# A change to a kernel

A Trainium2 kernel in Tile. Each change is traced through the code before it is run; then its result is given, and at the end why.

## The inputs

From the reference program:

~~~python
D_MODEL = 1024
BATCH = 1
SEQ = 2048
DEPTH = 1
N_MIXERS = 4
D_FF = 4 * D_MODEL
RMS_EPS = 1e-6
CONV_KERNEL = 31
SHORT_CONV = 3
FOX_HEADS = 16
FOX_HEAD_DIM = D_MODEL // FOX_HEADS
Q_BLOCK = 128
GLA_HEADS = 4
GLA_DK = D_MODEL // 2
GLA_DV = D_MODEL
GLA_DK_HEAD = GLA_DK // GLA_HEADS
GLA_DV_HEAD = GLA_DV // GLA_HEADS
GLA_GATE_RANK = 16
GLA_TAU = 16.0
GLA_CHUNK = 64
kernel_name = "interleaved_conv_fox_gla_hybrid"
_drawn_inputs = setup_inputs
def setup_inputs(seed: int = 0) -> dict:
    key = jax.random.key(seed)
    ks = iter(jax.random.split(key, 40))
    f32 = jnp.float32
    def nrm(shape, scale):
        return jax.random.normal(next(ks), shape, f32) * scale
    def gain(shape):
        return 1.0 + nrm(shape, 0.05)
    nA, nB, nC, nD = (_layers_of(m) for m in range(N_MIXERS))
    D = D_MODEL
    return {
        "x": nrm((BATCH, SEQ, D), 1.0),
        "mix_norm": gain((DEPTH, D)),
        "mlp_norm": gain((DEPTH, D)),
        "mlp_w1": nrm((DEPTH, D, D_FF), D ** -0.5),
        "mlp_w2": nrm((DEPTH, D_FF, D), D_FF ** -0.5),
        "a_w_in": nrm((nA, D, 2 * D), D ** -0.5),
        "a_b_in": nrm((nA, 2 * D), 0.02),
        "a_conv_w": nrm((nA, CONV_KERNEL, D), CONV_KERNEL ** -0.5),
        "a_conv_b": nrm((nA, D), 0.02),
        "a_ln_g": gain((nA, D)),
        "a_ln_b": nrm((nA, D), 0.02),
        "a_w_out": nrm((nA, D, D), D ** -0.5),
        "a_b_out": nrm((nA, D), 0.02),
        "b_w_in": nrm((nB, D, 3 * D), D ** -0.5),
        "b_conv_w": nrm((nB, SHORT_CONV, D), SHORT_CONV ** -0.5),
        "b_w_out": nrm((nB, D, D), D ** -0.5),
        "c_w_qkv": nrm((nC, D, 3 * D), D ** -0.5),
        "c_q_norm": gain((nC, FOX_HEAD_DIM)),
        "c_k_norm": gain((nC, FOX_HEAD_DIM)),
        "c_w_f": nrm((nC, D, FOX_HEADS), 0.1 * D ** -0.5),
        "c_b_f": 2.0 + nrm((nC, FOX_HEADS), 1.0),
        "c_w_out": nrm((nC, D, D), D ** -0.5),
        "d_w_in": nrm((nD, D, 2 * GLA_DK + 2 * GLA_DV), D ** -0.5),
        "d_w_g1": nrm((nD, D, GLA_GATE_RANK), D ** -0.5),
        "d_w_g2": nrm((nD, GLA_GATE_RANK, GLA_DK), GLA_GATE_RANK ** -0.5),
        "d_b_g": nrm((nD, GLA_DK), 0.02),
        "d_o_norm": gain((nD, GLA_DV_HEAD)),
        "d_w_out": nrm((nD, GLA_DV, D), GLA_DV ** -0.5),
    }
def setup_inputs(seed=0):
    import zlib
    import numpy as np
    out = dict(_drawn_inputs(seed))
    spreads = {}
    factors = {'a_b_in': 4.834, 'a_conv_b': 2.802, 'a_ln_b': 5.095, 'a_b_out': 3.09}
    for name, (base, spread) in spreads.items():
        noise = np.random.default_rng([zlib.crc32(name.encode()), seed]).standard_normal(out[name].shape)
        drawn = base * np.exp(spread * noise) if base else spread * noise
        out[name] = __import__('jax').numpy.asarray(drawn.astype(out[name].dtype))
    for name, factor in factors.items():
        out[name] = (out[name] * factor).astype(out[name].dtype)
    return out
~~~

## The kernel

This version passes the check below.

~~~python
from contextlib import ExitStack
import numpy as np
import concourse.bass as bass
import concourse.tile as tile
from concourse import mybir
from concourse._compat import with_exitstack
from concourse.masks import make_identity
F32 = mybir.dt.float32
F32R = mybir.dt.float32r
AF = mybir.ActivationFunctionType
ALU = mybir.AluOpType
PSUM = bass.MemoryType.PSUM
P = 128
D = 1024
S = 2048
F = 4096
TAPS = 31
HALO = TAPS - 1
EPS = 1e-6
T = 512
NB = S // T
KD = D // P
NF = F // P
G = 4
NG = NF // G
HK = 4
HW_ = HALO + T + 2
V_MIX, V_BIN, V_CB, V_LG, V_LB, V_BO, V_MLP = 0, 8, 24, 32, 40, 48, 56
NV = 64
@with_exitstack
def conformer_mlp(ctx: ExitStack, tc, xT, w_in, w_out, w1, w2, vecs, conv_w, outT):
    nc = tc.nc
    pool = lambda name, **k: ctx.enter_context(tc.tile_pool(name=name, **k))
    const = pool("const", bufs=1)
    sb = pool("sb", bufs=1)
    dram = pool("dram", bufs=1, space=bass.MemoryType.DRAM)
    psp = pool("psp", bufs=5, space=PSUM)
    psc = pool("psc", bufs=2, space=PSUM)
    psl = pool("psl", bufs=1, space=PSUM)
    vec = const.tile([P, NV], F32, name="vec")
    nc.sync.dma_start(vec, vecs)
    cw = const.tile([P, KD, TAPS], F32, name="cw")
    nc.sync.dma_start(cw, conv_w)
    ident = const.tile([P, P], F32, name="ident")
    make_identity(nc, ident)
    ones = const.tile([P, P], F32, name="ones")
    nc.vector.memset(ones, 1.0)
    inv = const.tile([P, P], F32, name="inv")
    nc.vector.memset(inv, 1.0 / D)
    mhalf = const.tile([P, NB], F32, name="mhalf")
    nc.gpsimd.memset(mhalf, -0.5)
    def v(col):
        return vec[:, col : col + 1]
    def split(src, tag, bufs, eng):
        hl = sb.tile([P, 2, T], F32R, name=tag, tag=tag, bufs=bufs)
        nc.scalar.copy(hl[:, 0, :], src)
        eng.tensor_sub(hl[:, 1, :], src, hl[:, 0, :].bitcast(F32))
        return hl
    def act_split(src, eng=nc.vector):
        return split(src, "act", 2 * KD, eng)
    def hid_split(src, eng=nc.vector):
        return split(src, "hid", 2 * G, eng)
    def load_w(src, eng=nc.vector, sp=None):
        raw = sb.tile([P, T], F32, name="raw", tag="raw", bufs=4)
        nc.sync.dma_start(raw, src)
        hl = sp(raw, eng) if sp else split(raw, "w", 6, eng)
        return hl.rearrange("p s (k m) -> p s k m", m=P)
    def mm(ps, ws, xs):
        n = len(ws) * HK
        for k in range(n):
            w = ws[k // HK]
            for i, (a, b) in enumerate(((0, 0), (0, 1), (1, 0))):
                nc.tensor.matmul(
                    ps,
                    lhsT=w[:, a, k % HK, :],
                    rhs=xs[k][:, b, :],
                    start=k == 0 and i == 0,
                    stop=k == n - 1 and i == 2,
                )
    def bank():
        return psp.tile([P, T], F32, name="ps", tag="ps")
    def wide():
        return sb.tile([P, HW_], F32, name="h", tag="h", bufs=2 * KD)
    def tmp(name, ln=False):
        return sb.tile([P, T], F32, name=name, tag="lt" if ln else "t", bufs=3 if ln else 4)
    def stream(name, src, n=T):
        t = sb.tile([P, HW_], F32, name=name, tag="st", bufs=5)
        nc.sync.dma_start(t[:, :n], src)
        return t[:, :n]
    def x_tile(k, b):
        return stream("xt", xT[k * P : (k + 1) * P, b * T : (b + 1) * T])
    class Stats:
        def __init__(self, ln, eng=nc.gpsimd):
            self.ln, self.eng, self.acc = ln, eng, None
        def bank(self):
            return psl.tile([P, T], F32, name="lps", tag="lps")
        def buf(self, name):
            return sb.tile([P, T], F32, name=name, tag="lstat" if self.ln else "stat", bufs=4 if self.ln else 4)
        def add(self, k, t, eng=None):
            eng = eng or self.eng
            if k == 0:
                self.acc = t
            elif k == 1:
                out = self.buf("acc")
                eng.tensor_add(out, self.acc, t)
                self.acc = out
            else:
                eng.tensor_add(self.acc, self.acc, t)
        def add_square(self, k, t, eng=None):
            q = tmp("sq", self.ln)
            nc.scalar.activation(q, t, AF.Square)
            self.add(k, q, eng)
        def mean(self):
            with tc.high_priority():
                pm = self.bank()
                nc.tensor.matmul(pm, lhsT=inv, rhs=self.acc, start=True, stop=True)
                out = self.buf("mean")
                nc.scalar.copy(out, pm)
            return out
        def rstd(self):
            with tc.high_priority():
                pv = self.bank()
                for t in range(T // P):
                    nc.tensor.matmul(
                        pv[:, t : t + 1],
                        lhsT=self.acc[:, t * P : (t + 1) * P],
                        rhs=inv[:, 0:1],
                        start=True,
                        stop=True,
                    )
                var = sb.tile([P, T // P], F32, name="var", tag="var", bufs=2)
                nc.vector.tensor_scalar_add(var, pv[:, : T // P], EPS)
                r = sb.tile([P, T // P], F32, name="r", tag="r", bufs=2)
                nc.gpsimd.tensor_tensor(r, var, mhalf, op=ALU.pow)
                dg = self.buf("dg")
                for t in range(T // P):
                    nc.vector.tensor_scalar_mul(dg[:, t * P : (t + 1) * P], ident, r[:, t : t + 1])
                pr = self.bank()
                nc.tensor.matmul(pr, lhsT=ones, rhs=dg, start=True, stop=True)
                out = self.buf("rstd")
                nc.scalar.copy(out, pr)
            return out
    def x_kept(k, b):
        t = wide()[:, :T]
        nc.sync.dma_start(t, xT[k * P : (k + 1) * P, b * T : (b + 1) * T])
        return t
    def scaled(k, x):
        hl = sb.tile([P, 2, T], F32R, name="act", tag="act", bufs=2 * KD)
        nc.scalar.mul(hl[:, 0, :], x, v(V_MIX + k))
        nc.vector.scalar_tensor_tensor(
            hl[:, 1, :], x, v(V_MIX + k), hl[:, 0, :].bitcast(F32), ALU.mult, ALU.subtract
        )
        return hl
    def normed(k, x, rs, sp):
        xn = tmp("xn")
        nc.vector.scalar_tensor_tensor(xn, x, v(V_MIX + k), rs, ALU.mult, ALU.mult)
        return sp(xn)
    tails = [const.tile([P, HALO], F32, name=f"tail{j}") for j in range(KD)]
    spill = [[dram.tile([P, HALO + T], F32, name=f"spill{j}_{i}") for i in range(2)] for j in range(KD)]
    conv_out = [[dram.tile([P, T], F32, name=f"conv{j}_{i}") for i in range(2)] for j in range(KD)]
    def glu_weights(j, eng=nc.gpsimd, sp=None):
        return [[load_w(w_in[c, h], eng, sp) for h in range(2)] for c in (j, KD + j)]
    def glu(j, b, w, xs, rs=None):
        pa, pg = bank(), bank()
        mm(pa, w[0], xs)
        mm(pg, w[1], xs)
        sg = tmp("sg")
        if rs is None:
            nc.scalar.activation(sg, pg, AF.Sigmoid, bias=v(V_BIN + KD + j))
        else:
            nc.vector.tensor_mul(sg, pg, rs)
            nc.scalar.activation(sg, sg, AF.Sigmoid, bias=v(V_BIN + KD + j))
            ar = tmp("ar")
            nc.vector.tensor_mul(ar, pa, rs)
            pa = ar
        keep = b < 2
        h = wide() if keep else sb.tile([P, HW_], F32, name="hs", tag="st", bufs=5)
        nc.vector.scalar_tensor_tensor(h[:, HALO : HALO + T], pa, v(V_BIN + j), sg, ALU.add, ALU.mult)
        if b == 0:
            nc.gpsimd.memset(h[:, :HALO], 0.0)
        else:
            nc.scalar.copy(h[:, :HALO], tails[j])
        if b < NB - 1:
            nc.scalar.copy(tails[j], h[:, T : T + HALO])
        if not keep:
            nc.sync.dma_start(spill[j][b - 2], h[:, : HALO + T])
        return h
    def conv(j, h):
        acc = psc.tile([P, T], F32, name="cacc", tag="cacc")
        nc.vector.tensor_scalar(acc, h[:, 0:T], cw[:, j, 0:1], v(V_CB + j), ALU.mult, ALU.add)
        for k in range(1, TAPS):
            out = acc if k < TAPS - 1 else h[:, HALO : HALO + T]
            nc.vector.scalar_tensor_tensor(out, h[:, k : k + T], cw[:, j, k : k + 1], acc, ALU.mult, ALU.add)
        return h[:, HALO : HALO + T]
    def ln_tail(j, xc, rs):
        y = tmp("y", True)
        nc.vector.tensor_mul(y, xc, rs)
        s = tmp("s", True)
        nc.scalar.activation(s, y, AF.Silu, scale=v(V_LG + j), bias=v(V_LB + j))
        return act_split(s)
    def conv_kept(hs):
        st = Stats(True)
        for j in range(KD):
            st.add(j, conv(j, hs[j]))
        return st
    def ln_kept(hs, st):
        mu = st.mean()
        for j in range(KD):
            xc = hs[j][:, HALO : HALO + T]
            nc.vector.tensor_sub(xc, xc, mu)
            st.add_square(j, xc, nc.vector)
        rs = st.rstd()
        return [ln_tail(j, hs[j][:, HALO : HALO + T], rs) for j in range(KD)]
    def centred(j, i, mu):
        c = stream("c", conv_out[j][i])
        nc.vector.tensor_sub(c, c, mu)
        return c
    def conv_spilled(i):
        st = Stats(True)
        for j in range(KD):
            c = conv(j, stream("hc", spill[j][i], HALO + T))
            st.add(j, c)
            nc.sync.dma_start(conv_out[j][i], c)
        mu = st.mean()
        for j in range(KD):
            st.add_square(j, centred(j, i, mu), nc.vector)
        return mu, st.rstd()
    def ln_spilled(i, mu, rs):
        return [ln_tail(j, centred(j, i, mu), rs) for j in range(KD)]
    def project(b, ss, eng=nc.vector):
        x2 = []
        st = Stats(False)
        for m in range(KD):
            w = [load_w(w_out[m, h], eng) for h in range(2)]
            ps = bank()
            mm(ps, w, ss)
            o = sb.tile([P, HW_], F32, name="h", tag="h", bufs=2 * KD)[:, :T]
            nc.vector.scalar_tensor_tensor(o, ps, v(V_BO + m), x_tile(m, b), ALU.add, ALU.add)
            x2.append(o)
            st.add_square(m, o)
        rs = st.rstd()
        xs = []
        for m in range(KD):
            xn = tmp("xn2")
            nc.vector.scalar_tensor_tensor(xn, x2[m], v(V_MLP + m), rs, ALU.mult, ALU.mult)
            xs.append(act_split(xn))
        return x2, xs
    def mlp_up(g, xs, eng=nc.vector):
        hid = [[] for _ in xs]
        for j in range(G):
            w = [load_w(w1[g * G + j, h], eng) for h in range(2)]
            for i, x in enumerate(xs):
                ps = bank()
                mm(ps, w, x)
                r = tmp("relu")
                nc.scalar.activation(r, ps, AF.Relu)
                s = tmp("s2")
                nc.scalar.activation(s, r, AF.Square)
                hid[i].append(hid_split(s))
        return hid
    def mlp_down(g, blocks, hid, x2, eng=nc.vector):
        for m in range(KD):
            w = load_w(w2[g, m], eng)
            for i, b in enumerate(blocks):
                ps = bank()
                mm(ps, [w], hid[i])
                nc.vector.tensor_add(x2[i][m], x2[i][m], ps)
                if g == NG - 1:
                    nc.sync.dma_start(outT[m * P : (m + 1) * P, b * T : (b + 1) * T], x2[i][m])
    def mlp(g, blocks, x2, xs, eng=nc.vector):
        mlp_down(g, blocks, mlp_up(g, xs, eng), x2, eng)
    xs, hs = {b: [] for b in range(NB)}, {0: [], 1: []}
    x0, w = [], [[], []]
    for k in range(KD):
        x0.append(x_kept(k, 0))
        if k % HK == 0:
            for i in range(2):
                w[i].append(load_w(w_in[i * KD, k // HK]))
        xs[0].append(scaled(k, x0[k]))
    st = Stats(False, nc.vector)
    for k in range(KD):
        st.add_square(k, x0[k])
    rs0 = st.rstd()
    ws = [w] + [glu_weights(1, nc.gpsimd, hid_split)]
    x1 = [x_kept(k, 1) for k in range(KD)]
    hs[0].append(glu(0, 0, ws[0], xs[0], rs0))
    st = Stats(False, nc.vector)
    for k in range(KD):
        st.add_square(k, x1[k])
    rs1 = st.rstd()
    ws.append(glu_weights(2, nc.gpsimd, hid_split))
    for k in range(KD):
        xs[1].append(normed(k, x1[k], rs1, act_split))
    hs[0] += [glu(j, 0, ws[j], xs[0], rs0) for j in (1, 2)]
    hs[1] += [glu(j, 1, ws[j], xs[1]) for j in range(3)]
    def late_blocks():
        st = Stats(False)
        for k in range(KD):
            yield st.add_square(k, x_tile(k, 2))
        rs = st.rstd()
        for k in range(KD):
            yield xs[2].append(normed(k, x_tile(k, 2), rs, lambda t: hid_split(t, nc.gpsimd)))
        st = Stats(False)
        for k in range(KD):
            yield st.add_square(k, x_tile(k, 3))
        rs = st.rstd()
        for k in range(KD):
            yield xs[3].append(normed(k, x_tile(k, 3), rs, lambda t: act_split(t, nc.gpsimd)))
    late = late_blocks()
    def advance(n):
        for _ in range(n):
            next(late, None)
    for j in range(3, KD):
        w = glu_weights(j)
        hs[0].append(glu(j, 0, w, xs[0], rs0))
        advance(3)
        hs[1].append(glu(j, 1, w, xs[1]))
        advance(3 if j < KD - 1 else KD)
    def glu_late(j):
        w = glu_weights(j)
        for b in (2, 3):
            glu(j, b, w, xs[b])
    for j in range(KD - 1):
        glu_late(j)
    ss = ln_kept(hs[0], conv_kept(hs[0]))
    a2, a = project(0, ss, nc.gpsimd)
    glu_late(KD - 1)
    for g in range(2):
        mlp(g, [0], [a2], [a], nc.gpsimd)
    hid = mlp_up(2, [a], nc.gpsimd)
    ss = ln_kept(hs[1], conv_kept(hs[1]))
    b2, b = project(1, ss, nc.gpsimd)
    mlp_down(2, [0], hid, [a2], nc.gpsimd)
    for g in range(3):
        mlp(g, [1], [b2], [b])
    for g in range(3, NG):
        mlp(g, [0, 1], [a2, b2], [a, b])
    st = [conv_spilled(i) for i in range(2)]
    ss = [ln_spilled(i, *st[i]) for i in range(2)]
    a2, a = project(2, ss[0])
    b2, b = project(3, ss[1])
    mlp(0, [2], [a2], [a])
    mlp(0, [3], [b2], [b])
    for g in range(1, NG):
        mlp(g, [2, 3], [a2, b2], [a, b])
def _tiles(w, group=HK):
    k, m = w.shape
    t = w.reshape(k // (group * P), group, P, m // P, P).transpose(3, 0, 2, 1, 4)
    return np.ascontiguousarray(t.reshape(m // P, k // (group * P), P, group * P))
def _cols(a):
    return a.reshape(-1, P).T
def kernel(**inputs):
    import concourse.bacc as bacc
    from concourse.bass_utils import run_bass_kernel_spmd
    a = {k: np.asarray(v) for k, v in inputs.items()}
    arrays = {
        "xT": np.ascontiguousarray(a["x"][0].T),
        "w_in": _tiles(a["a_w_in"][0]),
        "w_out": _tiles(a["a_w_out"][0]),
        "w1": _tiles(a["mlp_w1"][0]),
        "w2": np.ascontiguousarray(_tiles(a["mlp_w2"][0]).transpose(1, 0, 2, 3)),
        "vecs": np.ascontiguousarray(
            np.concatenate(
                [
                    _cols(a[n][0])
                    for n in ("mix_norm", "a_b_in", "a_conv_b", "a_ln_g", "a_ln_b", "a_b_out", "mlp_norm")
                ],
                axis=1,
            )
        ),
        "conv_w": np.ascontiguousarray(a["a_conv_w"][0].reshape(TAPS, KD, P).transpose(2, 1, 0)),
    }
    nc = bacc.Bacc("TRN2", target_bir_lowering=False, num_devices=1)
    args = [
        nc.dram_tensor(f"in_{n}", x.shape, mybir.dt.from_np(x.dtype), kind="ExternalInput").ap()
        for n, x in arrays.items()
    ]
    args.append(nc.dram_tensor("outT", (D, S), F32, kind="ExternalOutput").ap())
    with tile.TileContext(nc) as tc:
        conformer_mlp(tc, *args)
    r = run_bass_kernel_spmd(nc, [{f"in_{n}": x for n, x in arrays.items()}], core_ids=[0])
    return np.ascontiguousarray(r.results[0]["outT"].T)[None]
~~~

## The check

Each version is built for the chip and then run in the instruction-level simulator with its race detector on. The run must end, and the outputs must be finite and agree with the reference within bounds. A version can fail by a data race, a semaphore race, a deadlock, NaN or inf, wrong values, a read of memory that it has not written, or a refusal by the build. The simulator fills memory that was never written with NaN and refuses most reads of bytes that still belong to an earlier tile. Tile gives a tile its slot at its first write; tiles of one tag take their slots in the order in which the code first writes them, while other ready work may be reordered; a deadlock over slots is found when the kernel is built. The race detector takes semaphore waits and drains, with what follows from them, as order. Queue order serves between TensorE's matmuls and transposes, except in the row-tile case below; on another engine it does not order a compute instruction's write after an earlier compute instruction's read, whatever the distance. It also counts as data races, when nothing orders them, two engines on one PSUM bank and 32-partition quadrant, reads included; two matmuls from different row tiles of one tiling mode into one bank and quadrant; and two Pool instructions in which different Q7 cores both read or both write the same 16 partitions, the cores being counted from each operand's start partition. A wait on an engine's compute instruction covers its earlier compute instructions. Most reads of SBUF or PSUM bytes last written under another tensor's name are refused, padding included.

## Change 1, to the kernel above

~~~diff
--- before.py
+++ after.py
@@ -23,8 +23,9 @@
 NF = F // P
 G = 4
 NG = NF // G
-HK = 4
-HW_ = HALO + T + 2
+WAIT, GAP, LATE = 7, 9, 2
+START = ((8, 6), (18, 6))
+HT = HALO + T
 V_MIX, V_BIN, V_CB, V_LG, V_LB, V_BO, V_MLP = 0, 8, 24, 32, 40, 48, 56
 NV = 64
 @with_exitstack
@@ -43,48 +44,76 @@
     nc.sync.dma_start(cw, conv_w)
     ident = const.tile([P, P], F32, name="ident")
     make_identity(nc, ident)
-    ones = const.tile([P, P], F32, name="ones")
-    nc.vector.memset(ones, 1.0)
+    nc.vector.tensor_scalar_mul(ident, ident, float(D))
     inv = const.tile([P, P], F32, name="inv")
     nc.vector.memset(inv, 1.0 / D)
+    inv_r = const.tile([P, P], F32R, name="inv_r")
+    nc.scalar.copy(inv_r, inv)
     mhalf = const.tile([P, NB], F32, name="mhalf")
     nc.gpsimd.memset(mhalf, -0.5)
     def v(col):
         return vec[:, col : col + 1]
-    def split(src, tag, bufs, eng):
-        hl = sb.tile([P, 2, T], F32R, name=tag, tag=tag, bufs=bufs)
+    def halves(hl, src, eng):
         nc.scalar.copy(hl[:, 0, :], src)
         eng.tensor_sub(hl[:, 1, :], src, hl[:, 0, :].bitcast(F32))
+    def act_tile():
+        return sb.tile([P, 2, T], F32R, name="act", tag="act", bufs=2 * KD)
+    def hid_tile():
+        return sb.tile([P, 2, T], F32R, name="hid", tag="hid", bufs=2 * G)
+    def act_split(src, eng=nc.vector):
+        hl = act_tile()
+        halves(hl, src, eng)
         return hl
-    def act_split(src, eng=nc.vector):
-        return split(src, "act", 2 * KD, eng)
     def hid_split(src, eng=nc.vector):
-        return split(src, "hid", 2 * G, eng)
-    def load_w(src, eng=nc.vector, sp=None):
-        raw = sb.tile([P, T], F32, name="raw", tag="raw", bufs=4)
+        hl = hid_tile()
+        halves(hl, src, eng)
+        return hl
+    def raw_w():
+        return sb.tile([P, KD * P], F32, name="raw", tag="raw", bufs=2)
+    def w_tile():
+        return sb.tile([P, 2, KD * P], F32R, name="w", tag="w", bufs=3)
+    def load_w(src, eng=nc.vector):
+        raw, hl = raw_w(), w_tile()
         nc.sync.dma_start(raw, src)
-        hl = sp(raw, eng) if sp else split(raw, "w", 6, eng)
-        return hl.rearrange("p s (k m) -> p s k m", m=P)
-    def mm(ps, ws, xs):
-        n = len(ws) * HK
-        for k in range(n):
-            w = ws[k // HK]
+        halves(hl, raw, eng)
+        return lambda k, a: hl[:, a, k * P : (k + 1) * P]
+    tasks = []
+    def poll():
+        for t in list(tasks):
+            t[1] -= 1
+            while t[1] <= 0:
+                n = next(t[0], None)
+                if n is None:
+                    tasks.remove(t)
+                    break
+                t[1] = n
+    def spawn(gen):
+        tasks.append([gen, 1])
+        return tasks[-1]
+    def finish(t):
+        for _ in t[0]:
+            pass
+        if t in tasks:
+            tasks.remove(t)
+    def mm(ps, w, xs):
+        for k, x in enumerate(xs):
             for i, (a, b) in enumerate(((0, 0), (0, 1), (1, 0))):
                 nc.tensor.matmul(
                     ps,
-                    lhsT=w[:, a, k % HK, :],
-                    rhs=xs[k][:, b, :],
+                    lhsT=w(k, a),
+                    rhs=x[:, b, :],
                     start=k == 0 and i == 0,
-                    stop=k == n - 1 and i == 2,
+                    stop=k == len(xs) - 1 and i == 2,
                 )
+            poll()
     def bank():
         return psp.tile([P, T], F32, name="ps", tag="ps")
-    def wide():
-        return sb.tile([P, HW_], F32, name="h", tag="h", bufs=2 * KD)
+    def halo_tile():
+        return sb.tile([P, HT], F32, name="h", tag="h", bufs=2 * KD)
     def tmp(name, ln=False):
         return sb.tile([P, T], F32, name=name, tag="lt" if ln else "t", bufs=3 if ln else 4)
-    def stream(name, src, n=T):
-        t = sb.tile([P, HW_], F32, name=name, tag="st", bufs=5)
+    def stream(name, src, n=T, tag="st"):
+        t = sb.tile([P, HT], F32, name=name, tag=tag, bufs=3)
         nc.sync.dma_start(t[:, :n], src)
         return t[:, :n]
     def x_tile(k, b):
@@ -94,8 +123,9 @@
             self.ln, self.eng, self.acc = ln, eng, None
         def bank(self):
             return psl.tile([P, T], F32, name="lps", tag="lps")
-        def buf(self, name):
-            return sb.tile([P, T], F32, name=name, tag="lstat" if self.ln else "stat", bufs=4 if self.ln else 4)
+        def buf(self, name, dtype=F32):
+            tag, bufs = ("lstat", 3) if self.ln else ("stat", 4)
+            return sb.tile([P, T], dtype, name=name, tag=tag, bufs=bufs)
         def add(self, k, t, eng=None):
             eng = eng or self.eng
             if k == 0:
@@ -117,35 +147,53 @@
                 out = self.buf("mean")
                 nc.scalar.copy(out, pm)
             return out
-        def rstd(self):
+        def token_rstd(self):
+            pv = self.bank()
+            for t in range(T // P):
+                nc.tensor.matmul(
+                    pv[:, t : t + 1],
+                    lhsT=self.acc[:, t * P : (t + 1) * P],
+                    rhs=inv[:, 0:1],
+                    start=True,
+                    stop=True,
+                )
             with tc.high_priority():
-                pv = self.bank()
-                for t in range(T // P):
-                    nc.tensor.matmul(
-                        pv[:, t : t + 1],
-                        lhsT=self.acc[:, t * P : (t + 1) * P],
-                        rhs=inv[:, 0:1],
-                        start=True,
-                        stop=True,
-                    )
                 var = sb.tile([P, T // P], F32, name="var", tag="var", bufs=2)
                 nc.vector.tensor_scalar_add(var, pv[:, : T // P], EPS)
                 r = sb.tile([P, T // P], F32, name="r", tag="r", bufs=2)
                 nc.gpsimd.tensor_tensor(r, var, mhalf, op=ALU.pow)
-                dg = self.buf("dg")
-                for t in range(T // P):
-                    nc.vector.tensor_scalar_mul(dg[:, t * P : (t + 1) * P], ident, r[:, t : t + 1])
-                pr = self.bank()
-                nc.tensor.matmul(pr, lhsT=ones, rhs=dg, start=True, stop=True)
+                rr = sb.tile([P, 2, T // P], F32R, name="rr", tag="rr", bufs=2)
+                nc.vector.tensor_copy(rr[:, 0, :], r)
+                nc.vector.tensor_sub(rr[:, 1, :], r, rr[:, 0, :].bitcast(F32))
+                dg = []
+                for i in range(2):
+                    dg.append(self.buf("dg", F32R))
+                    for t in range(T // P):
+                        half = rr[:, i, t : t + 1].bitcast(F32)
+                        nc.vector.tensor_scalar_mul(dg[i][:, t * P : (t + 1) * P], ident, half)
+            return dg
+        def spread(self, dg):
+            pr = self.bank()
+            for i in range(2):
+                nc.tensor.matmul(pr, lhsT=inv_r, rhs=dg[i], start=i == 0, stop=i == 1)
+            with tc.high_priority():
                 out = self.buf("rstd")
                 nc.scalar.copy(out, pr)
             return out
+        def rstd(self):
+            with tc.high_priority():
+                return self.spread(self.token_rstd())
+        def rstd_later(self, wait, gap):
+            yield wait
+            dg = self.token_rstd()
+            yield gap
+            return self.spread(dg)
     def x_kept(k, b):
-        t = wide()[:, :T]
+        t = halo_tile()[:, :T]
         nc.sync.dma_start(t, xT[k * P : (k + 1) * P, b * T : (b + 1) * T])
         return t
     def scaled(k, x):
-        hl = sb.tile([P, 2, T], F32R, name="act", tag="act", bufs=2 * KD)
+        hl = act_tile()
         nc.scalar.mul(hl[:, 0, :], x, v(V_MIX + k))
         nc.vector.scalar_tensor_tensor(
             hl[:, 1, :], x, v(V_MIX + k), hl[:, 0, :].bitcast(F32), ALU.mult, ALU.subtract
@@ -158,12 +206,22 @@
     tails = [const.tile([P, HALO], F32, name=f"tail{j}") for j in range(KD)]
     spill = [[dram.tile([P, HALO + T], F32, name=f"spill{j}_{i}") for i in range(2)] for j in range(KD)]
     conv_out = [[dram.tile([P, T], F32, name=f"conv{j}_{i}") for i in range(2)] for j in range(KD)]
-    def glu_weights(j, eng=nc.gpsimd, sp=None):
-        return [[load_w(w_in[c, h], eng, sp) for h in range(2)] for c in (j, KD + j)]
-    def glu(j, b, w, xs, rs=None):
+    def glu_weights(j, eng=nc.gpsimd):
+        return [load_w(w_in[c], eng) for c in (j, KD + j)]
+    def glu_weights_early(j, eng):
+        out = []
+        for c in (j, KD + j):
+            raw = raw_w()
+            nc.sync.dma_start(raw, w_in[c])
+            hl = [hid_split(raw[:, h * T : (h + 1) * T], eng) for h in range(2)]
+            out.append(lambda k, a, hl=hl: hl[k // 4][:, a, k % 4 * P : (k % 4 + 1) * P])
+        return out
+    def glu_mm(w, xs):
         pa, pg = bank(), bank()
         mm(pa, w[0], xs)
         mm(pg, w[1], xs)
+        return pa, pg
+    def glu(j, b, pa, pg, rs=None):
         sg = tmp("sg")
         if rs is None:
             nc.scalar.activation(sg, pg, AF.Sigmoid, bias=v(V_BIN + KD + j))
@@ -174,7 +232,7 @@
             nc.vector.tensor_mul(ar, pa, rs)
             pa = ar
         keep = b < 2
-        h = wide() if keep else sb.tile([P, HW_], F32, name="hs", tag="st", bufs=5)
+        h = halo_tile() if keep else sb.tile([P, HT], F32, name="hs", tag="st", bufs=3)
         nc.vector.scalar_tensor_tensor(h[:, HALO : HALO + T], pa, v(V_BIN + j), sg, ALU.add, ALU.mult)
         if b == 0:
             nc.gpsimd.memset(h[:, :HALO], 0.0)
@@ -192,12 +250,12 @@
             out = acc if k < TAPS - 1 else h[:, HALO : HALO + T]
             nc.vector.scalar_tensor_tensor(out, h[:, k : k + T], cw[:, j, k : k + 1], acc, ALU.mult, ALU.add)
         return h[:, HALO : HALO + T]
-    def ln_tail(j, xc, rs):
+    def normalised(j, xc, rs):
         y = tmp("y", True)
         nc.vector.tensor_mul(y, xc, rs)
         s = tmp("s", True)
         nc.scalar.activation(s, y, AF.Silu, scale=v(V_LG + j), bias=v(V_LB + j))
-        return act_split(s)
+        return s
     def conv_kept(hs):
         st = Stats(True)
         for j in range(KD):
@@ -210,45 +268,48 @@
             nc.vector.tensor_sub(xc, xc, mu)
             st.add_square(j, xc, nc.vector)
         rs = st.rstd()
-        return [ln_tail(j, hs[j][:, HALO : HALO + T], rs) for j in range(KD)]
-    def centred(j, i, mu):
-        c = stream("c", conv_out[j][i])
-        nc.vector.tensor_sub(c, c, mu)
-        return c
-    def conv_spilled(i):
+        return [act_split(normalised(j, hs[j][:, HALO : HALO + T], rs)) for j in range(KD)]
+    def ln_spilled(i):
         st = Stats(True)
         for j in range(KD):
-            c = conv(j, stream("hc", spill[j][i], HALO + T))
+            c = conv(j, stream("hc", spill[j][i], HT, "hc"))
             st.add(j, c)
             nc.sync.dma_start(conv_out[j][i], c)
         mu = st.mean()
         for j in range(KD):
-            st.add_square(j, centred(j, i, mu), nc.vector)
-        return mu, st.rstd()
-    def ln_spilled(i, mu, rs):
-        return [ln_tail(j, centred(j, i, mu), rs) for j in range(KD)]
+            c = stream("c", conv_out[j][i], tag="hc")
+            nc.vector.tensor_sub(c, c, mu)
+            st.add_square(j, c, nc.vector)
+            nc.sync.dma_start(conv_out[j][i], c)
+        rs = st.rstd()
+        for j in range(KD):
+            s = normalised(j, stream("xc", conv_out[j][i], tag="hc"), rs)
+            nc.sync.dma_start(conv_out[j][i], s)
+    def fetch(i):
+        return [act_split(stream("s", conv_out[j][i])) for j in range(KD)]
     def project(b, ss, eng=nc.vector):
-        x2 = []
+        x2, xs = [], []
         st = Stats(False)
         for m in range(KD):
-            w = [load_w(w_out[m, h], eng) for h in range(2)]
+            w = load_w(w_out[m], eng)
             ps = bank()
             mm(ps, w, ss)
-            o = sb.tile([P, HW_], F32, name="h", tag="h", bufs=2 * KD)[:, :T]
+            o = halo_tile()[:, :T]
             nc.vector.scalar_tensor_tensor(o, ps, v(V_BO + m), x_tile(m, b), ALU.add, ALU.add)
             x2.append(o)
             st.add_square(m, o)
-        rs = st.rstd()
-        xs = []
-        for m in range(KD):
-            xn = tmp("xn2")
-            nc.vector.scalar_tensor_tensor(xn, x2[m], v(V_MLP + m), rs, ALU.mult, ALU.mult)
-            xs.append(act_split(xn))
-        return x2, xs
+        def norm():
+            rs = yield from st.rstd_later(WAIT, GAP)
+            for m in range(KD):
+                xn = tmp("xn2")
+                nc.vector.scalar_tensor_tensor(xn, x2[m], v(V_MLP + m), rs, ALU.mult, ALU.mult)
+                xs.append(act_split(xn))
+                yield 1
+        return x2, xs, spawn(norm())
     def mlp_up(g, xs, eng=nc.vector):
         hid = [[] for _ in xs]
         for j in range(G):
-            w = [load_w(w1[g * G + j, h], eng) for h in range(2)]
+            w = load_w(w1[g * G + j], eng)
             for i, x in enumerate(xs):
                 ps = bank()
                 mm(ps, w, x)
@@ -260,93 +321,106 @@
         return hid
     def mlp_down(g, blocks, hid, x2, eng=nc.vector):
         for m in range(KD):
-            w = load_w(w2[g, m], eng)
+            if m % 2 == 0:
+                w = load_w(w2[g, m // 2], eng)
             for i, b in enumerate(blocks):
                 ps = bank()
-                mm(ps, [w], hid[i])
+                mm(ps, lambda k, a: w(m % 2 * G + k, a), hid[i])
                 nc.vector.tensor_add(x2[i][m], x2[i][m], ps)
                 if g == NG - 1:
                     nc.sync.dma_start(outT[m * P : (m + 1) * P, b * T : (b + 1) * T], x2[i][m])
     def mlp(g, blocks, x2, xs, eng=nc.vector):
         mlp_down(g, blocks, mlp_up(g, xs, eng), x2, eng)
     xs, hs = {b: [] for b in range(NB)}, {0: [], 1: []}
-    x0, w = [], [[], []]
+    raws, first = [raw_w(), raw_w()], [w_tile(), w_tile()]
+    x0 = []
     for k in range(KD):
         x0.append(x_kept(k, 0))
-        if k % HK == 0:
+        if k % 4 == 0:
             for i in range(2):
-                w[i].append(load_w(w_in[i * KD, k // HK]))
+                part = slice(k * P, (k + 4) * P)
+                nc.sync.dma_start(raws[i][:, part], w_in[i * KD][:, part])
+                halves(first[i][:, :, part], raws[i][:, part], nc.vector)
         xs[0].append(scaled(k, x0[k]))
-    st = Stats(False, nc.vector)
-    for k in range(KD):
-        st.add_square(k, x0[k])
-    rs0 = st.rstd()
-    ws = [w] + [glu_weights(1, nc.gpsimd, hid_split)]
+    ws = [[lambda k, a, hl=hl: hl[:, a, k * P : (k + 1) * P] for hl in first]]
+    def start(b, x, out):
+        st = Stats(False, nc.vector)
+        for k in range(KD):
+            st.add_square(k, x[k])
+        rs = yield from st.rstd_later(*START[b])
+        out.append(rs)
+        if b:
+            for k in range(KD):
+                xs[b].append(normed(k, x[k], rs, act_split))
+                yield 1
+    rs0 = []
+    t0 = spawn(start(0, x0, rs0))
+    poll()
+    ws.append(glu_weights_early(1, nc.vector))
     x1 = [x_kept(k, 1) for k in range(KD)]
-    hs[0].append(glu(0, 0, ws[0], xs[0], rs0))
-    st = Stats(False, nc.vector)
-    for k in range(KD):
-        st.add_square(k, x1[k])
-    rs1 = st.rstd()
-    ws.append(glu_weights(2, nc.gpsimd, hid_split))
-    for k in range(KD):
-        xs[1].append(normed(k, x1[k], rs1, act_split))
-    hs[0] += [glu(j, 0, ws[j], xs[0], rs0) for j in (1, 2)]
-    hs[1] += [glu(j, 1, ws[j], xs[1]) for j in range(3)]
-    def late_blocks():
+    pss = [glu_mm(ws[0], xs[0])]
+    t1 = spawn(start(1, x1, []))
+    ws.append(glu_weights_early(2, nc.gpsimd))
+    pss.append(glu_mm(ws[1], xs[0]))
+    finish(t0)
+    hs[0] += [glu(j, 0, *pss[j], rs0[0]) for j in range(2)]
+    hs[0].append(glu(2, 0, *glu_mm(ws[2], xs[0]), rs0[0]))
+    finish(t1)
+    hs[1] += [glu(j, 1, *glu_mm(ws[j], xs[1])) for j in range(3)]
+    def late(b, sp):
         st = Stats(False)
         for k in range(KD):
-            yield st.add_square(k, x_tile(k, 2))
-        rs = st.rstd()
+            st.add_square(k, x_tile(k, b))
+            yield LATE
+        rs = yield from st.rstd_later(WAIT, GAP)
         for k in range(KD):
-            yield xs[2].append(normed(k, x_tile(k, 2), rs, lambda t: hid_split(t, nc.gpsimd)))
-        st = Stats(False)
-        for k in range(KD):
-            yield st.add_square(k, x_tile(k, 3))
-        rs = st.rstd()
-        for k in range(KD):
-            yield xs[3].append(normed(k, x_tile(k, 3), rs, lambda t: act_split(t, nc.gpsimd)))
-    late = late_blocks()
-    def advance(n):
-        for _ in range(n):
-            next(late, None)
+            xs[b].append(normed(k, x_tile(k, b), rs, lambda t: sp(t, nc.gpsimd)))
+            yield LATE
+    t2 = spawn(late(2, hid_split))
     for j in range(3, KD):
         w = glu_weights(j)
-        hs[0].append(glu(j, 0, w, xs[0], rs0))
-        advance(3)
-        hs[1].append(glu(j, 1, w, xs[1]))
-        advance(3 if j < KD - 1 else KD)
+        hs[0].append(glu(j, 0, *glu_mm(w, xs[0]), rs0[0]))
+        if j == 6:
+            finish(t2)
+            t3 = spawn(late(3, act_split))
+        hs[1].append(glu(j, 1, *glu_mm(w, xs[1])))
+    finish(t3)
     def glu_late(j):
         w = glu_weights(j)
         for b in (2, 3):
-            glu(j, b, w, xs[b])
+            glu(j, b, *glu_mm(w, xs[b]))
     for j in range(KD - 1):
         glu_late(j)
     ss = ln_kept(hs[0], conv_kept(hs[0]))
-    a2, a = project(0, ss, nc.gpsimd)
+    a2, a, t = project(0, ss, nc.gpsimd)
     glu_late(KD - 1)
-    for g in range(2):
+    finish(t)
+    for g in range(4):
         mlp(g, [0], [a2], [a], nc.gpsimd)
-    hid = mlp_up(2, [a], nc.gpsimd)
+    hid = mlp_up(4, [a], nc.gpsimd)
     ss = ln_kept(hs[1], conv_kept(hs[1]))
-    b2, b = project(1, ss, nc.gpsimd)
-    mlp_down(2, [0], hid, [a2], nc.gpsimd)
-    for g in range(3):
-        mlp(g, [1], [b2], [b])
-    for g in range(3, NG):
+    b2, b, t = project(1, ss, nc.gpsimd)
+    mlp_down(4, [0], hid, [a2], nc.gpsimd)
+    finish(t)
+    for g in range(5):
+        mlp(g, [1], [b2], [b], nc.gpsimd if g == 0 else nc.vector)
+    for g in range(5, NG):
         mlp(g, [0, 1], [a2, b2], [a, b])
-    st = [conv_spilled(i) for i in range(2)]
-    ss = [ln_spilled(i, *st[i]) for i in range(2)]
-    a2, a = project(2, ss[0])
-    b2, b = project(3, ss[1])
-    mlp(0, [2], [a2], [a])
+    for i in range(2):
+        ln_spilled(i)
+    ss = [fetch(i) for i in range(2)]
+    a2, a, ta = project(2, ss[0])
+    b2, b, tb = project(3, ss[1])
+    finish(ta)
+    mlp(0, [2], [a2], [a], nc.gpsimd)
+    finish(tb)
     mlp(0, [3], [b2], [b])
     for g in range(1, NG):
         mlp(g, [2, 3], [a2, b2], [a, b])
-def _tiles(w, group=HK):
+def _tiles(w, group, side=1):
     k, m = w.shape
-    t = w.reshape(k // (group * P), group, P, m // P, P).transpose(3, 0, 2, 1, 4)
-    return np.ascontiguousarray(t.reshape(m // P, k // (group * P), P, group * P))
+    t = w.reshape(k // (group * P), group, P, m // (side * P), side, P).transpose(0, 3, 2, 4, 1, 5)
+    return np.ascontiguousarray(t.reshape(k // (group * P), m // (side * P), P, side * group * P))
 def _cols(a):
     return a.reshape(-1, P).T
 def kernel(**inputs):
@@ -355,10 +429,10 @@
     a = {k: np.asarray(v) for k, v in inputs.items()}
     arrays = {
         "xT": np.ascontiguousarray(a["x"][0].T),
-        "w_in": _tiles(a["a_w_in"][0]),
-        "w_out": _tiles(a["a_w_out"][0]),
-        "w1": _tiles(a["mlp_w1"][0]),
-        "w2": np.ascontiguousarray(_tiles(a["mlp_w2"][0]).transpose(1, 0, 2, 3)),
+        "w_in": _tiles(a["a_w_in"][0], KD)[0],
+        "w_out": _tiles(a["a_w_out"][0], KD)[0],
+        "w1": _tiles(a["mlp_w1"][0], KD)[0],
+        "w2": _tiles(a["mlp_w2"][0], G, 2),
         "vecs": np.ascontiguousarray(
             np.concatenate(
                 [
~~~

### Trace

1. Hunks in order.
- Constants: `HW_` (544) becomes `HT` (542); `WAIT, GAP, LATE, START` are added.
- `ident` is scaled by D in place; `ones` is removed; `inv_r` (F32R) is new.
- Tags: "raw" [P,1024] ×2, "w" [P,2,1024] ×3, "st" ×3, new "hc" ×3, "lstat" ×3. `poll/spawn/finish` interleave generators after each k of `mm`.
- `rstd` splits into `token_rstd` ("lps", "var", "r", "rr", two `dg`) and `spread` ("lps", `rstd`).
- `glu_weights_early` uses "hid"; `glu_mm` is split from `glu` ("ps" ×5).
- `ln_spilled` writes `conv_out` three times; `fetch` reads it.
- `project` defers its norm; `mlp_down` loads two m per weight tile.
- The main schedule and the host `_tiles` layouts change.

2. Layouts. With group 8, `w_in[c][p, k*P+j] = W[k*P+p, c*P+j]`, which matches `hl[:, a, k*P:(k+1)*P]`. For `w2`, the free order is (side, k, j), so chunk `m % 2 * G + k` of `w2[g, m//2]` is right; m=7, k=3 gives chunk 7 of pair 3. The early lambda sends k=5 to `hl[1]`, columns 128:256, raw columns 640:768. Correct.

3. Arithmetic. `dg[i] = D·ident·half`, and `lhsT=inv_r` holds 1/1024, so `pr` sums to hi+lo = r. `start=i == 0` opens the group once. `inv_r` is written by `nc.scalar.copy(inv_r, inv)` before use. The four `pv[:, t:t+1]` matmuls are single groups; the Trainium skill (PSUM — Partial Sum Buffer) states that a first matmul clears bits, not data. VectorE now writes F32R outputs and reads a bitcast slice as a pointer scalar; the passing `eng.tensor_sub(hl[:, 1, :], ...)` writes F32R from VectorE, and the scalar starts 4-byte aligned in SBUF. Whether the builder objects to `tensor_copy` into F32R, the Trainium skill does not say.

4. SBUF per partition, pool `sb`: act 16×4096=65536; hid 8×4096=32768; raw 8192; w 3×8192=24576; h 16×2176=34816; t 8192; lt 6144; st 3×2176=6528; hc 6528; stat 8192; lstat 6144; var, r, rr under 200. Sum about 207,800; `const` adds about 4,000. Against the passing version: st+hc 13056 against 10880 (+2176), lstat −2048, rr +64, `inv_r` replaces `ones`. Growth is about 190 bytes on a total near 211,700, with about 212,992 usable. It fits narrowly.

5. Start, by polls. `poll()` runs `start(0)`: eight squares, then `yield 8`. `glu_mm(ws[0])` gives 16 polls: poll 8 emits `token_rstd`, poll 14 `spread`, so `rs0` exists and `finish(t0)` is empty. `start(1)` begins at the first poll of `glu_mm(ws[1])`, waits 18, and its `token_rstd` lands inside `glu_mm(ws[2])`, whose polls also fill `xs[1]` before it is read.

6. Can "ps" lock? `pss` holds 4 banks; `glu_mm(ws[2])` takes the fifth and then one freed by `glu(0,0)`. That glu needs `rs0` and an "h" slot. All 16 "h" slots hold x0 and x1, but x0 is read only by `scaled` and `add_square`, which precede it, so its slots return. "hid" holds 4+4=8 early weight tiles, exactly its count.

7. Can "stat" (4) lock? Order: acc0, dg, dg, rs0, then acc1 (acc0 freed after `pv`), dg, dg (reusing the slots freed after `pr`), then rs1. At rs1: rs0 is live and acc1 is freed. Four suffice. In the j loop rs0 stays live to j=7. `late(2)`: acc, dg, dg, then rs2 in acc's slot. `late(3)` starts after `finish(t2)`: acc3, dg, then the second dg and rs3 need rs2's slot, which frees once the `normed` calls of block 2 finish. Those need "hid" slots, freed after `glu_mm(ws[j], xs[1])` for j<3. No cycle.

8. `late(3)` and "act". Its tiles need xs[0]'s slots, released after `glu_mm(w, xs[0])` at j=7. Polls after the spawn: adds at 1,3,…,15; at 17 `yield 7`; `token_rstd` at 24; `spread` at 33. j=6 block 1 gives polls 1–16, j=7 block 0 gives 17–32. The first act write is at 33, after the last xs[0] matmul is traced. Closed by that count.

9. `glu_weights` takes two "w" tiles of three; both are read for both blocks, and the next pair's second tile follows the release of an earlier one. `raws` are freed by `halves`. No lock.

10. `ln_kept` with "lstat" 3. `st.add`: acc. `mean`: mu. Then `add_square(0)` resets `self.acc` to q, and k=1 allocates acc′: three allocations, acc freed after the `pm` matmul. `token_rstd`: dg0 takes acc's slot, dg1 takes mu's (last read by `tensor_sub(xc, xc, mu)` at j=7) or acc′'s; `rstd` takes the one left. At most dg0, dg1, rstd are live. In `ln_spilled` mu now dies in the second loop, so the same count holds; rs of i=0 dies in its third loop, which uses only "hc" and "lt".

11. "act" around block 0. During `ln_kept(hs[0])`, xs[2] sits in "hid", xs[3] holds 8 act slots until `glu_late(7)`, and `ss` takes xs[1]'s 8. `norm()` polls inside `glu_late(7)`: start at 1, `token_rstd` at 8, `spread` at 17, act writes from 17. They take `ss`'s slots, freed when `project`'s matmuls end. `project`'s `o` tiles take hs[0]'s "h" slots, freed by `normalised`. `mlp_up` takes "hid" after xs[2] is done. `glu`'s `hs` on "st" ends at its spill DMA.

12. Block 1. `ss` takes xs[3]'s act slots; `b` takes those of `ss`. `mlp_down(4,[0])` gives 32 polls, which complete `b` before `finish(t)`. Groups: block 0 runs 0–3, 4, 5–7; block 1 runs 0–4, 5–7. All eight are covered, and output DMAs occur at g=7.

13. Blocks 2 and 3. `fetch` needs 16 act slots, freed after `mlp_up(7)`. `ta` polls inside `project(3)`'s 64 polls and takes ss[0]'s slots; the closure keeps its own `st`, `x2`. `tb` writes act from poll 17 of `mlp(0,[2])`, into ss[1]'s freed slots. The single "lps" bank is always evacuated by `tensor_scalar_add` or `scalar.copy`, which need only a free "stat" slot.

14. `conv_out[j][i]`: written, streamed, rewritten from `c`, streamed, rewritten from `s`, fetched. Each rewrite's source is computed from the tile that the preceding read filled, so the overwrite follows that read's completion; each read of a pool tile gets Tile's wait on the write. At j=0, `self.acc = t` holds an "hc" slot until `tensor_add` at k=1; three slots allow it. `stream` reads only `t[:, :n]`, which it wrote; `spill` covers 542 columns.

15. Weighing. Layouts, counts and slot orders close. The riskiest new accesses are the in-place `conv_out` rewrites, closed by `nc.vector.tensor_sub(c, c, mu)` chaining read to write, and the act write at poll 33, closed by step 8. Residual risks are a slot deadlock from scheduler reordering, the tight space, and the F32R copy. The version is expected to pass.

Verdict before the run: it passes the check (chance of passing: 70 in 100).

### Result

The version passed the check.

## Why change 1 passed

A near version read memory that it had not written, or went out of bounds:

~~~text
RuntimeError: Attempt to read data for sbuf tensor w_128 (id: 22) accessed memory that's uninitialized
~~~

From that version to this one (the hunks that bear on the fault; 12 others are left out):

~~~diff
--- before.py
+++ after.py
@@ -24,6 +24,6 @@
 G = 4
 NG = NF // G
-START_W = ((0, 0, 2), (1, 1, 2), (2, 0, 2), (3, 1, 2), (4, 0, 2), (4, 1, 2), (6, 0, 2), (6, 1, 2))
-WAIT, GAP, LATE, START = 6, 8, 2, ((6, 8), (6, 8))
+WAIT, GAP, LATE = 7, 9, 2
+START = ((8, 6), (18, 6))
 HT = HALO + T
 V_MIX, V_BIN, V_CB, V_LG, V_LB, V_BO, V_MLP = 0, 8, 24, 32, 40, 48, 56
@@ -324,15 +335,12 @@
     raws, first = [raw_w(), raw_w()], [w_tile(), w_tile()]
     x0 = []
-    parts = {(k, i): (k, n) for k, i, n in START_W}
     for k in range(KD):
         x0.append(x_kept(k, 0))
-        for i in range(2):
-            if (k, i) in parts:
-                j, n = parts[k, i]
-                part = slice(j * P, (j + n) * P)
+        if k % 4 == 0:
+            for i in range(2):
+                part = slice(k * P, (k + 4) * P)
                 nc.sync.dma_start(raws[i][:, part], w_in[i * KD][:, part])
                 halves(first[i][:, :, part], raws[i][:, part], nc.vector)
         xs[0].append(scaled(k, x0[k]))
-    nc.sync.dma_start(cw, conv_w)
     ws = [[lambda k, a, hl=hl: hl[:, a, k * P : (k + 1) * P] for hl in first]]
     def start(b, x, out):
~~~

The version holds at the hand-made fill of the two `first` weight tiles, which are written in column parts instead of by `load_w`. `mm` reads `hl[:, a, k * P : (k + 1) * P]` for k = 0 to 7, so each tile needs all eight chunks written. With `if k % 4 == 0`, `for i in range(2)` and `part = slice(k * P, (k + 4) * P)`, both tiles get columns 0:512 at k=0 and 512:1024 at k=4.

The near version built its parts from `START_W` with `parts[k, i] = (k, n)`, so each part began at chunk k. For i=0 the entries k = 0, 2, 4, 6 cover chunks 0 to 7. For i=1 the entries k = 1, 3, 4, 6 cover chunks 1-2, 3-4, 4-5 and 6-7, so chunk 0, columns 0:128 of `first[1]`, was never written. The first matmul of `mm(pg, w[1], xs)` reads it. The message reports an uninitialized read of `w_128`, a tile named "w", likely `first[1]`.

The rule comes from the message and the check: for most reads, every byte read must first be written under that name. The code shows the coverage. A chip run of either version is not run.

The trace in hindsight. The forecast was right, but the trace never checked the coverage of `first`, the place where the near version broke; step 9 only says "`raws` are freed by `halves`". Steps 5 to 13, on slot orders, carried the verdict.

Step 4 holds on a recount of "Sum about 207,800": the listed terms sum to 207,616 before var, r and rr, which its "under 200" does cover, so the total stands; its "growth is about 190 bytes" also recounts as 192. Step 7 is false in "the second dg and rs3 need rs2's slot": acc3 is last read by the `pv` matmuls, so the second `dg` can take its slot, and rs3 is first written by the copy of `pr`, after the last reads of both `dg` tiles, so it can take a `dg` slot. Step 13 is false in "need only a free "stat" slot": `tensor_scalar_add` writes `var`, of tag "var", and under `Stats(True)` the copy writes an "lstat" tile. Neither error changes the verdict.

The build and run settle the doubts on space, the F32R `tensor_copy` and slot deadlock. Step 4 rested on an estimated `const` size.

To carry over. When a tile is filled in column parts by a loop or table instead of one full write, list the written slices per tile and compare them with every slice that the matmuls read.
